# A change to a kernel

A Trainium2 kernel in Tile. Each change is traced through the code before it is run; then its result is given, and at the end why.

## The inputs

From the reference program:

~~~python
D_MODEL = 1024
BATCH = 1
SEQ = 1024
DEPTH = 1
DEC_BATCH = 8
DEC_SEQ = 8
PAST_LEN = 4096
PAGE_SIZE = 128
N_HEADS = 16
N_KV_HEADS = 4
HEAD_DIM = 64
Q_PER_KV = N_HEADS // N_KV_HEADS
ATTN_WIDTH = N_HEADS * HEAD_DIM
KV_WIDTH = N_KV_HEADS * HEAD_DIM
WINDOW = 128
BLOCK = 128
SSM_WIDTH = D_MODEL // 2
SSM_GROUP = 16
SSM_GROUPS = SSM_WIDTH // SSM_GROUP
SSM_STATE = 64
DT_MIN = 1e-3
DT_MAX = 1e-1
D_FF = 2816
IN_WIDTH = ATTN_WIDTH + 2 * KV_WIDTH + SSM_WIDTH + 2 * D_MODEL
SPLIT_POINTS = (
    ATTN_WIDTH,
    ATTN_WIDTH + KV_WIDTH,
    ATTN_WIDTH + 2 * KV_WIDTH,
    ATTN_WIDTH + 2 * KV_WIDTH + SSM_WIDTH,
    ATTN_WIDTH + 2 * KV_WIDTH + SSM_WIDTH + D_MODEL,
)
RMS_EPS = 1e-6
NEG_BIG = -1e30
kernel_name = 'hybrid_swa_sink_s5_macaron_step'
~~~

The reference program's inputs, by name, type and shape:

~~~text
x_prompt: float32 [1, 1024, 1024]
x_sample: float32 [8, 8, 1024]
cache_k_win: float32 [1, 8, 128, 4, 64]
cache_v_win: float32 [1, 8, 128, 4, 64]
state_ssm_re: float32 [1, 8, 32, 64]
state_ssm_im: float32 [1, 8, 32, 64]
ffn_a_norm: float32 [1, 1024]
ffn_a_gate: float32 [1, 1024, 2816]
ffn_a_up: float32 [1, 1024, 2816]
ffn_a_down: float32 [1, 2816, 1024]
mix_norm: float32 [1, 1024]
w_in: float32 [1, 1024, 4096]
attn_sinks: float32 [1, 16]
ssm_lambda_re: float32 [1, 32, 64]
ssm_lambda_im: float32 [1, 32, 64]
ssm_log_dt: float32 [1, 32]
ssm_b_re: float32 [1, 32, 64, 16]
ssm_b_im: float32 [1, 32, 64, 16]
ssm_c_re: float32 [1, 32, 16, 64]
ssm_c_im: float32 [1, 32, 16, 64]
ssm_d: float32 [1, 512]
glu_a: float32 [1, 512, 1024]
glu_b: float32 [1, 512, 1024]
w_out: float32 [1, 1024, 1024]
ffn_b_norm: float32 [1, 1024]
ffn_b_gate: float32 [1, 1024, 2816]
ffn_b_up: float32 [1, 1024, 2816]
ffn_b_down: float32 [1, 2816, 1024]
final_norm: float32 [1024]
~~~

## The kernel

This version passes the check below. Parts that the changes do not touch are left out, as marked.

~~~python
import math
from contextlib import ExitStack
import concourse.bass as bass
import concourse.tile as tile
from concourse import mybir
F32 = mybir.dt.float32
F32R = mybir.dt.float32r
AF = mybir.ActivationFunctionType
OP = mybir.AluOpType
D = 1024
KC = 8
QC = 272
HC = 2 * QC
# ... lines 14 to 16 left out
T = 1088
NB = 43
NG = 32
# ... lines 20 to 55 left out
class Kern:
# ... lines 57 to 60 left out
        s.per = E(tc.tile_pool(name="per", bufs=1))
        s.psum = E(tc.tile_pool(name="psum", bufs=1, space=bass.MemoryType.PSUM))
# ... lines 63 to 65 left out
        s.pending = []
# ... lines 67 to 71 left out
    def bank(s, tag, name):
        return s.psum.tile([128, 512], F32, tag=tag, bufs={"d": 3, "a": 2, "b": 2, "m": 1}[tag], name=name)
    def B(s, shape, name, dt=F32R):
        return s.per.tile(shape, dt, tag="B", bufs=NB, name=name)
    def t(s, name, n=408):
        return s.per.tile([128, n], F32, tag="t", bufs=6, name=name)
    def sm(s, shape, name, dt=F32):
        return s.per.tile(shape, dt, tag="s", bufs=5, name=name)
    def small(s, shape, name, bufs=1):
        return s.per.tile(shape, F32, tag="sm_" + name, bufs=bufs, name=name)
    def dr(s, shape, name):
        return s.dram.tile(shape, F32, name=name)
    def split(s, raw, hi, lo, eng=None):
        s.nc.scalar.activation(hi, raw, AF.Copy)
        (eng or s.nc.vector).tensor_sub(lo, raw, hi.bitcast(F32))
    def mm3(s, ps, ops, every=8, more=False):
        n = 3 * len(ops)
        i = 0
        for wh, wl, xh, xl in ops:
# ... lines 91 to 96 left out
        for _ in range(n):
# ... lines 98 to 105 left out
    def consts(s):
# ... lines 107 to 111 left out
        nc.scalar.activation(one, one, AF.Silu)
        s.id = s.c1[:, C_ID:C_ID + 128]
        s.sgn = s.c1[:, C_SG:C_SG + 1]
        s.gains = s.cst.tile([128, 4, KC], F32, name="gains")
        for i, n in enumerate(("ffn_a_norm", "mix_norm", "ffn_b_norm", "final_norm")):
# ... lines 117 to 127 left out
    def spread(s, c, r, ph):
        ps = s.bank("m", f"rbc{ph}_{c}")
        for i, m in s.tiles_of(c):
            s.nc.tensor.transpose(ps[:, i * 128:i * 128 + m], r[:m, i:i + 1].to_broadcast([m, 128]), s.id[:m, :m])
        return ps
    def h_of(s, c, k, rbc, g, eng=None):
        o, n = CH[c]
        if k not in s.hh:
            s.hh[k], s.hl[k] = s.B([128, T], f"hh{k}"), s.B([128, T], f"hl{k}")
        t = s.t(f"hraw{g}_{c}_{k}")
        s.nc.vector.scalar_tensor_tensor(t[:, :n], s.x[k][:, o:o + n], s.gains[:, g, k:k + 1], rbc[:, :n], op0=OP.mult, op1=OP.mult)
        s.split(t[:, :n], s.hh[k][:, o:o + n], s.hl[k][:, o:o + n], eng or s.nc.gpsimd)
    def hsplit(s, sub, op, raw, eng):
        hi, lo = s.B([128, 4, QC], f"{op}h{sub}"), s.B([128, 4, QC], f"{op}l{sub}")
        s.split(raw, hi, lo, eng)
        s.hop[sub, op] = hi, lo
    def hop_steps(s, sub, R, plain=False):
        V = s.nc.vector
        t = {}
        def get(k):
            return t[k] if k in t else R[k]
        def sum(n, a, b, into):
            def f():
                x = s.B([128, 4, QC], f"{n}raw{sub}", F32) if into is None else get(into)
                V.tensor_sub(x, get(a), get(b))
                t[n] = x
            return f
        def h(n, k):
            return lambda: s.hsplit(sub, n, get(k), V)
        st = [sum("t1", (1, 0), (0, 0), (0, 0)), sum("t2", (1, 1), "t1", None), h("t2", "t2"), h("t1", "t1"),
              sum("t3", (1, 1), (1, 0), (1, 0)), h("t3", "t3"), sum("t4", (0, 1), "t2", "t2"), h("t4", "t4")]
        if not plain:
            st = [h("b11", (0, 0))] + st[:4] + [h("b21", (0, 1))] + st[4:] + [h("b22", (1, 1))]
        return st
    def need_op(s, sub, op):
        while (sub, op) not in s.hop:
            s.pop()
        return s.hop[sub, op]
    def quarters(s, sub):
        return {(e, i): s.B([128, 4, QC], f"raw{e}{i}_{sub}", F32) for e in range(2) for i in range(2)}
    def normed(s, c):
        sub, e = divmod(c - 10, 2)
        o = CH[c][0]
        if e == 0:
            s.R = s.quarters(sub)
        R = s.R
# ... lines 174 to 186 stand in the diff
        xt, w, wr = {}, {}, {}
        def load(i):
            m = 128 if i < 8 else 64
            t = s.B([128, D], f"xt{i}", F32)
            src = s.a["x_prompt"][0, i * 128:(i + 1) * 128, :] if i < 8 else s.a["x_sample"].rearrange("b t d -> (b t) d")
            nc.sync.dma_start(t[:m], src)
            xt[i] = t, m
        def wload(j):
            st = {}
            for n in ("gate", "up"):
                s.wtile(s.a[f"ffn_a_{n}"][0, :, j * 128:(j + 1) * 128], f"{n}c{j}", st, n)
                wr[j, n] = st[n]
                w[j, n] = s.B([128, KC, 128], f"{n}c{j}h"), s.B([128, KC, 128], f"{n}c{j}l")
        def wsplit(j, n, i):
            q = slice(4 * i, 4 * i + 4)
            h, l = w[j, n]
            s.split(wr[j, n][:, q], h[:, q], l[:, q], P)
        for i in range(3):
            load(i)
        wload(0)
        for i in range(3, 5):
            load(i)
        X = [s.B([128, 2, HC], f"x0_{q}", F32) for q in range(4)]
# ... lines 210 to 225 left out
        def tr(ps, c, i, k):
            t, m = xt[i]
            TE.transpose(ps[:, c:c + m], t[:m, k * 128:(k + 1) * 128], s.id[:m, :m])
        T0 = {(0, 0): 0, (0, 1): 2, (1, 0): 4, (1, 1): 6}
        rb, R, bt = {}, {}, {}
        def bc(sub, e):
            i0 = T0[sub, e]
            ps = s.bank("m", f"rbp{sub}{e}")
            for i in range(i0, min(i0 + 3, 9)):
                q, n = grp[i]
                m = xt[i][1]
                TE.transpose(ps[:, (i - i0) * 128:(i - i0) * 128 + m], ms[q][:m, n:n + 1].to_broadcast([m, 128]), s.id[:m, :m])
            o = sub * HC + e * QC - i0 * 128
            rb[sub, e] = ps[:, o:o + QC]
        def raw(sub, e, k):
            if (sub, e, k // 4) not in R:
                R[sub, e, k // 4] = s.B([128, 4, QC], f"raw{e}{k // 4}_{sub}", F32) if sub == 0 else Y[e, k // 4]
            r = R[sub, e, k // 4]
            x = X[k // 2][:, k % 2, e * QC:(e + 1) * QC] if sub == 0 else r[:, k % 4, :]
            V.scalar_tensor_tensor(r[:, k % 4, :], x, s.gains[:, 0, k:k + 1], rb[sub, e], op0=OP.mult, op1=OP.mult)
        def hilo(sub, e, k, lo):
            n = f"b{k // 4 + 1}{e + 1}"
            if (sub, n) not in s.hop:
                s.hop[sub, n] = s.B([128, 4, QC], f"{n}h{sub}"), s.B([128, 4, QC], f"{n}l{sub}")
            h, l = s.hop[sub, n]
            r = R[sub, e, k // 4][:, k % 4, :]
# ... lines 252 to 255 left out
        def spill(sub, q):
            d = s.xd
            if sub == 0:
                nc.sync.dma_start(d[2 * q:2 * q + 2, :, 0:HC].rearrange("k p t -> p k t"), X[q])
            else:
                e, i = divmod(q, 2)
                nc.sync.dma_start(d[4 * i:4 * i + 4, :, HC + e * QC:HC + (e + 1) * QC].rearrange("k p t -> p k t"), Y[e, i])
# ... lines 263 to 277 left out
        s.hop = {}
        ps = [s.bank(t, f"xtr0_{k}") for k, t in enumerate("mdddaabb")]
# ... lines 280 to 304 left out
        hid = {}
        def feed(sub, e):
            out = [lambda: raw(sub, e, 0)]
            for k in range(KC):
                def f(k=k):
                    hilo(sub, e, k, False)
                    if k + 1 < KC:
                        raw(sub, e, k + 1)
                    hilo(sub, e, k, True)
                out.append(f)
# ... lines 315 to 318 left out
        def steps(sub):
            Rq = {(e, i): R[sub, e, i] for e in range(2) for i in range(2)}
            hs[sub] = s.hop_steps(sub, Rq, True)
        def hstep(sub, i):
            return lambda: hs[sub][i]()
        prep = g.prep()
        def nextp():
            next(prep, None)
# ... lines 327 to 329 left out
        todo = {}
        def put(p, *fs):
            todo.setdefault(p, []).extend(fs)
        for k in range(KC - 1):
            put((0, k), f00[k + 2])
        for k in range(KC):
            put((0, k), lambda k=k: xcopy(k, 384, p4[k // 2][:, k % 2 * 256:k % 2 * 256 + 256], A))
        put((0, 1), lambda: wsplit(0, "gate", 1))
        put((0, 2), lambda: wsplit(0, "up", 1), lambda: stats(3))
        put((0, 3), lambda: stats(4), lambda: rstd(1))
        put((0, 7), lambda: bc(0, 1), f01[0], f01[1])
        for k in range(KC - 1):
            put((1, k), f01[k + 2])
        for i, (n, h) in enumerate((("gate", 0), ("up", 0), ("gate", 1), ("up", 1))):
            put((1, 2 * i), lambda n=n, h=h: wsplit(1, n, h))
        for q in range(4):
            put((1, 4 + q), lambda q=q: spill(0, q))
# ... lines 347 to 350 left out
        for k in range(KC):
# ... lines 352 to 359 left out
        for q in range(4):
            put((3, 1), lambda q=q: spill(1, q))
# ... lines 362 to 364 left out
        for k in range(KC - 2):
            put((4, k), f10[k + 3])
        put((4, 7), lambda: bc(1, 1), f11[0], f11[1])
        for k in range(KC - 1):
            put((5, k), f11[k + 2])
        put((4, 0), g.load)
        put((6, 0), lambda: steps(1))
        for i in range(8):
            put((6, i), hstep(1, i))
        for k in range(KC):
# ... lines 375 to 408 stand in the diff
        if m == 0:
            s.sq[c] = s.t(f"sqsum{ph}_{c}")
            nc.scalar.activation(s.sq[c][:, :n], s.x[m][:, o:o + n], AF.Square)
            return
        t = s.t(f"sqt{ph}_{c}_{m}")
        nc.scalar.activation(t[:, :n], s.x[m][:, o:o + n], AF.Square)
        s.sq_flush()
# ... lines 416 to 421 left out
    def norm_steps(s, c, ph, g, raw=None):
        nc = s.nc
        st = {}
        sq = s.sq[c]
        def one():
            ps = s.bank("m", f"ssp{ph}_{c}")
# ... lines 428 to 437 left out
        def h(k):
            s.h_of(c, k, st["rbc"], g)
            if k == KC - 1:
                s.hready = c + 1
        pre = [lambda: None] * 3 + [one] + [lambda: None] * 2 + [two]
        if raw:
            return pre + [lambda k=k: raw(k, st["rbc"]) for k in range(KC)]
        return pre + [lambda k=k: h(k) for k in range(KC)]
    def wtile(s, src, name, st, key):
        r = s.B([128, KC, 128], "r" + name, F32)
        s.nc.sync.dma_start(r, src.rearrange("(k p) f -> p k f", p=128))
        st[key] = r
    def wsplit(s, st, key, shape, name, eng=None):
        hi, lo = s.B(shape, name + "h"), s.B(shape, name + "l")
        s.split(st[key], hi, lo, eng)
        st[key] = hi, lo
    def hops(s, w, c, w2=None):
# ... lines 455 to 466 stand in the diff
        steps = []
        for n in range(N):
            steps += [("P1", n)] + ([("D", n - 1)] if n else []) + [(k, n) for k in ("P6", "P5", "P27")]
        steps.append(("D", N - 1))
        made = {"P1": ("a11",), "D": ("a22", "s4"), "P6": ("s2",), "P5": ("s1",), "P27": ("s3", "a12")}
        def load(n):
            if n >= N:
                return
            j = units[n][0][0]
            st_ = {}
            for w in ("gate", "up"):
                s.wtile(s.a[f"ffn_{ph}_{w}"][0, :, j * 128:(j + 1) * 128], f"{w}{ph}{j}_{n}", st_, w)
            raw[n] = st_["gate"], st_["up"]
# ... lines 480 to 493 left out
        def tasks(i):
# ... lines 495 to 506 left out
            if i + 1 < len(steps):
                kind, n = steps[i + 1]
                if kind in ("P6", "D"):
                    out.append(lambda: sums(kind, n))
            return out
        def prod(ps, n, a, sub, b, more):
            w = ops[n, a]
            bh, bl = s.need_op(sub, b)
            yield from s.mm3(ps[:, :QC], [(w[:, 0, k, :], w[:, 1, k, :], bh[:, k, :], bl[:, k, :]) for k in range(4)], 6, more)
        def half(j, sub):
            if j not in hid:
                hid[j] = s.B([128, T], f"hid{ph}{j}", F32)
            o = sub * HC
            return hid[j][:, o:o + QC], hid[j][:, o + QC:o + HC]
        def p1(n, e):
            j, sub = units[n][e]
            x = s.bank("ab"[n % 2], f"X{ph}{j}_{sub}")
            h1, h2 = half(j, sub)
            st[n, e] = d = {"X": x, "h1": h1, "h2": h2}
            yield from prod(x, n, "a11", sub, "b11", False)
            A.activation(h1, x[:, :QC], AF.Copy)
            yield
        def p6(n, e):
            j, sub = units[n][e]
            d = st[n, e]
            yield from prod(d["X"], n, "s2", sub, "t2", True)
            d["u"] = s.t(f"u{ph}{j}_{sub}")[:, :QC]
            A.activation(d["u"], d["X"][:, :QC], AF.Copy)
            yield
        def p5(n, e):
            j, sub = units[n][e]
            d = st[n, e]
            d["V"] = s.bank("d", f"V{ph}{j}_{sub}")
            yield from prod(d["V"], n, "s1", sub, "t1", False)
            yield
        def p2(n, e):
            j, sub = units[n][e]
            d = st[n, e]
            y = s.bank("d", f"Y{ph}{j}_{sub}")
            yield from prod(y, n, "a12", sub, "b21", False)
            V.tensor_add(d["h1"], d["h1"], y[:, :QC])
            A.activation(d["h1"], d["h1"], AF.Silu)
            yield
        def p7(n, e):
            j, sub = units[n][e]
            d = st[n, e]
            yield from prod(d["X"], n, "s3", sub, "t3", True)
            A.activation(d["h2"], d["V"][:, :QC], AF.Copy)
            V.tensor_add(d["h2"], d["h2"], d["X"][:, :QC])
            yield
        def p4(n, e):
            j, sub = units[n][e]
            d = st[n, e]
            yield from prod(d["X"], n, "a22", sub, "t4", True)
            V.tensor_mul(d["h1"], d["h1"], d["X"][:, :QC])
            yield
        def p3(n, e):
            j, sub = units[n][e]
            d = st[n, e]
            yield from prod(d["V"], n, "s4", sub, "b22", True)
            V.tensor_add(d["u"], d["u"], d["V"][:, :QC])
# ... lines 568 to 574 stand in the diff
            def load(u):
                load(0)
            def prep(u):
                for i in range(-1, LEAD):
                    for f in tasks(i):
                        f()
                        yield
            def main(u):
                s.hop_live = True
                for i, (kind, n) in enumerate(steps):
                    if kind == "P1":
                        load(n + 1)
                    es = range(len(units[n]))
# ... lines 588 to 596 left out
                    for p in parts:
                        for _ in p:
# ... lines 599 to 603 left out
                            yield None if n < N - 1 else "load" if kind in ("P1", "P6") or i < len(steps) - 3 else "open"
                    for f in fs:
                        f()
                s.hop = {}
        return U()
# ... lines 609 to 611 left out
    def d_unit(s, ph, js, last=None):
        nc = s.nc
        stt = {}
        class U:
            st = stt
            def load(u):
                st = u.st
                for j in js:
                    r = s.B([128, D], f"rdown{ph}{j}", F32)
                    nc.sync.dma_start(r, s.a[f"ffn_{ph}_down"][0, j * 128:(j + 1) * 128, :])
                    st[j] = r
                    r = s.B([128, T], f"rhid{ph}{j}", F32)
                    nc.sync.dma_start(r, s.hd[j])
                    s.hid[j] = r
                if js[0] == 0:
                    s.need_x(0)
            def prep(u):
                st = u.st
                eng = s.nc.vector
                for j in js:
                    hi, lo = s.B([128, T], f"hidh{ph}{j}"), s.B([128, T], f"hidl{ph}{j}")
                    s.split(s.hid[j], hi, lo, eng)
                    s.hid[j] = hi, lo
                    yield
                    s.wsplit(st, j, [128, D], f"dn{ph}{j}", eng)
                    yield
            def one(u, m, c):
# ... lines 639 to 641 left out
                ps = s.bank("ddadb"[u.n % 5], f"psd{ph}{js[0]}_{m}_{c}")
                yield from s.mm3(ps[:, :n], [(st[j][0][:, m * 128:(m + 1) * 128], st[j][1][:, m * 128:(m + 1) * 128],
                                              s.hid[j][0][:, o:o + n], s.hid[j][1][:, o:o + n]) for j in js])
                xs = s.need_x(m)[:, o:o + n]
                nc.vector.scalar_tensor_tensor(xs, ps[:, :n], 0.5, xs, op0=OP.mult, op1=OP.add)
            def main(u):
                if last is None:
                    order = [(0, 0), (0, 1), (1, 0), (1, 1), (0, 2), (1, 2)] + [(m, c) for m in range(2, KC) for c in range(3)]
                    for i, (m, c) in enumerate(order):
                        yield from u.one(m, c)
                        if i % 2:
                            yield
                    return
                for c in range(3):
                    for m in range(KC):
                        yield from u.one(m, c)
                        s.sq_add(c, m, last[0])
                        yield
                    s.sq_flush()
                    s.pending += s.norm_steps(c, *last)
        return U()
    def last_unit(s, ph, js):
        nc = s.nc
        V, A, TE = nc.vector, nc.scalar, nc.tensor
        u = s.d_unit(ph, js)
        st = u.st
        xt, rs = {}, {}
        def main():
            rs["g"] = s.B([128, D], "gfin", F32)
            nc.sync.dma_start(rs["g"], s.a["final_norm"].unsqueeze(0).to_broadcast([128, D]))
            def trans(i):
                o, m = i * 128, 128 if i < 8 else 64
                xt[i] = s.B([128, D], f"xf{i}", F32)
                for hf in range(2):
                    ps = s.bank("ab"[hf], f"xft{i}_{hf}")
                    for q in range(4):
                        TE.transpose(ps[:m, q * 128:(q + 1) * 128], s.x[hf * 4 + q][:, o:o + m], s.id)
                    A.activation(xt[i][:m, hf * 512:(hf + 1) * 512], ps[:m], AF.Copy)
            trans(0)
            yield
            for i in range(9):
# ... lines 683 to 687 left out
                for hf in range(2):
                    sl = slice(hf * 512, hf * 512 + 512)
                    ps = s.bank("d", f"psl{i}_{hf}")
                    yield from s.mm3(ps[:m], [(s.hid[j][0][:, o:o + m], s.hid[j][1][:, o:o + m], st[j][0][:, sl], st[j][1][:, sl]) for j in js])
                    V.scalar_tensor_tensor(x[:m, sl], ps[:m], 0.5, x[:m, sl], op0=OP.mult, op1=OP.add)
                    jk = s.sm([128, 512], f"jk{i}_{hf}")
                    A.activation(jk[:m], x[:m, sl], AF.Square, accum_out=two[:m, hf:hf + 1])
                    if hf == 0 and i:
                        out(i - 1)
                    if hf:
# ... lines 698 to 705 left out
        def out(i):
            o, m = i * 128, 128 if i < 8 else 64
            x = xt[i]
            dst = s.o[0][0, o:o + 128, :] if i < 8 else s.o[1].rearrange("b t d -> (b t) d")
            for hf in range(2):
                sl = slice(hf * 512, hf * 512 + 512)
                V.scalar_tensor_tensor(x[:m, sl], x[:m, sl], rs[i][:m], rs["g"][:m, sl], op0=OP.mult, op1=OP.mult)
                (nc.sync, nc.scalar)[hf].dma_start(dst[:, sl], x[:m, sl])
        u.main = main
        return u
    def ssm_setup(s):
        nc, a = s.nc, s.a
        V, A = nc.vector, nc.scalar
        s.tab1, s.tab2, s.tab3 = s.dr([NG, 128, 320], "tab1"), s.dr([NG, 128, 256], "tab2"), s.dr([NG, 128, 256], "tab3")
        kpad = s.dr([16, NG, 256], "kpad")
        prm, ae, inp = s.B([128, 34, 32], "prm", F32), s.B([128, T], "ae", F32), s.B([128, 2, 512], "ssmin", F32)
        s.keep = s.small([128, 3, 32], "keep")
        free = list(range(34))
        def P():
            return prm[:, free.pop(0), :]
# ... lines 726 to 734 stand in the diff
        def load_part(q):
# ... lines 736 to 751 stand in the diff
            nc.tensor.transpose(ps[:, i * 32:(i + 1) * 32], lam[:, i, :], s.id[:32, :32])
        lr, li, dt, mg, ang = P(), P(), P(), P(), P()
        V.tensor_copy(lr, ps[:, 0:32])
        V.tensor_copy(li, ps[:, 32:64])
        yield
        e, c, p0 = P(), P(), P()
        V.memset(e, EULER)
# ... lines 759 to 762 left out
        nc.gpsimd.tensor_tensor(p0, e, ldt, op=OP.pow)
        for _ in range(4):
            yield
        V.scalar_tensor_tensor(c, ldt, ECORR, p0, op0=OP.mult, op1=OP.mult)
# ... lines 767 to 784 left out
        hf, z, s2, c2, sn, cs = P(), P(), P(), P(), P(), P()
        V.tensor_scalar(hf, r, 0.5, None, op0=OP.mult)
        V.tensor_mul(z, hf, hf)
# ... lines 788 to 793 left out
        V.scalar_tensor_tensor(s2, s2, 1.0, hf, op0=OP.add, op1=OP.mult)
        V.tensor_scalar(c2, c2, 1.0, None, op0=OP.add)
        V.scalar_tensor_tensor(sn, s2, 2.0, c2, op0=OP.mult, op1=OP.mult)
# ... lines 797 to 799 left out
        V.tensor_scalar(t8, ang, 8.0, None, op0=OP.mult)
        p8, q8 = turns(t8)
        yield
        V.tensor_scalar(rhi, p8, M14, None, op0=OP.add)
        V.tensor_scalar(rhi, rhi, M14, None, op0=OP.subtract)
# ... lines 805 to 807 left out
        V.scalar_tensor_tensor(c, ld, ECORR, p1, op0=OP.mult, op1=OP.mult)
# ... lines 809 to 822 left out
        den, rd, nr, fr, fi, t1, t2 = hf, z, s2, c2, sn, cs, ang
# ... lines 824 to 828 left out
        V.tensor_scalar(nr, ar, 1.0, None, op0=OP.subtract)
# ... lines 830 to 840 left out
        def bc(x, n):
            return x.unsqueeze(1).to_broadcast([128, n, 32])
# ... lines 843 to 859 left out
        V.tensor_scalar(EI, EI, sg, None, op0=OP.mult)
        V.tensor_scalar(AR, AR, ns, None, op0=OP.mult)
# ... lines 862 to 864 left out
        for q in range(8):
            g0 = 4 * q
            it = inp[:, q % 2, :]
            gs = slice(g0, g0 + 4)
            def coef(x, lo, hi):
                n = hi - lo
                return x[:, lo:hi, gs].rearrange("p t g -> p g t").unsqueeze(3).to_broadcast([128, 4, n, 16])
            def chan(x, n):
                return x.rearrange("p (g c) -> p g c", g=4).unsqueeze(2).to_broadcast([128, 4, n, 16])
            pc = s.bank("m", f"cT{q}")
# ... lines 875 to 881 left out
            V.tensor_mul(W, coef(EI, 0, 8), chan(bsw, 8))
            yield
            V.tensor_add(S, S, W)
            yield
            yield
            pv = s.bank("m", f"vl{q}")
            for g in range(4):
# ... lines 889 to 896 stand in the diff
            yield
# ... lines 898 to 904 stand in the diff
            for g in range(4):
                nc.tensor.matmul(pk[:16, g * 128:(g + 1) * 128], S[:, g, 0, :], C[:, g, 0:8, :].rearrange("p t c -> p (t c)"), start=True, stop=True)
            ks = s.sm([16, 4, 128], f"ks{q}")
            A.activation(ks, pk[:16].rearrange("p (g x) -> p g x", g=4), AF.Copy)
            dg = s.small([16, 4, 16], "dg", 2)
# ... lines 910 to 916 stand in the diff
            yield
# ... lines 918 to 924 stand in the diff
            ph, kk = s.sm([128, 4, 128], f"ph{q}"), s.sm([128, 4, 128], f"kk{q}")
            kc = s.sm([128, 4, 128], f"kc{q}")
            iob = io.unsqueeze(1).to_broadcast([128, 4, 128])
            lo = s.sm([128, 4, 128], f"lo{q}")
            V.tensor_mul(ph, iob, rhi[:, gs].unsqueeze(2).to_broadcast([128, 4, 128]))
            V.tensor_mul(lo, iob, rlo[:, gs].unsqueeze(2).to_broadcast([128, 4, 128]))
            yield
            V.tensor_add(kk, ph, lo)
            V.tensor_scalar(kk, kk, 1.0 / PI2, MAG, op0=OP.mult, op1=OP.add)
            yield
            V.tensor_scalar(kc, kk, MAG, C14, op0=OP.subtract, op1=OP.mult)
            V.tensor_scalar(kk, kk, MAG, PI2 - C14, op0=OP.subtract, op1=OP.mult)
            yield
            V.tensor_sub(ph, ph, kc)
            V.tensor_sub(lo, lo, kk)
            yield
            V.tensor_add(ph, ph, lo)
            V.tensor_scalar(ph, ph, PIC, -PIC, op0=OP.min, op1=OP.max)
            yield
            A.activation(kk, ph, AF.Sin, scale=0.5)
            A.activation(kk, kk, AF.Square)
# ... lines 946 to 956 stand in the diff
        for j in range(4):
            u = s.B([128, 8, 136], f"U{j}", F32)
            for r in range(8):
                s.nc.sync.dma_start(u[r * 16:(r + 1) * 16], s.ud[j * 128:(j + 1) * 128, 7 - r, :].rearrange("(g c) b -> c g b", c=16))
            s.U.append(u)
    def state_load(s):
        nc, a = s.nc, s.a
        s.hz = s.B([128, T], "hz", F32)
# ... lines 965 to 974 left out
    def state_in(s):
        nc = s.nc
        h, z, w = s.h0r
        ps = s.bank("m", "h0T")
        for i in range(4):
            nc.tensor.transpose(ps[:, i * 128:(i + 1) * 128], h[:, i, :], s.id)
        nc.scalar.activation(z[:, :, 0:8], ps[:, 0:256].rearrange("p (b g) -> p g b", g=NG), AF.Copy)
        nc.scalar.activation(w, ps[:, 256:512].rearrange("p (b g) -> p g b", g=NG), AF.Copy)
# ... lines 983 to 986 left out
    def tab_load(s, i):
        g, n = s.batches[i]
        t1, t2, t3 = (s.B([128, n, w], f"tab{x}_{i}", F32) for x, w in ((1, 320), (2, 256), (3, 256)))
        for t, d in ((t1, s.tab1), (t2, s.tab2), (t3, s.tab3)):
            s.nc.sync.dma_start(t, d[g:g + n].rearrange("g p x -> p g x"))
        s.tabs[i] = t1, t2, t3
    def ssm_core(s):
        nc = s.nc
        V, A = nc.vector, nc.scalar
        s.yd = s.dr([128, NG, 136], "yd")
        batches, tabs, load = s.batches, s.tabs, s.tab_load
        st = {}
        def u(g):
            return s.U[g // 8][:, g % 8, :]
        def front(i):
            g, n = batches[i]
            t1, _, t3 = tabs[i]
            pv, pw = s.bank("a", f"sv{i}"), s.bank("b", f"sw{i}")
# ... lines 1005 to 1020 left out
            for j in range(n):
                V.tensor_tensor_scan(G3[:, j, :], s.keep[:, 0, g + j:g + j + 1].to_broadcast([128, 128]), x3[:, j, :], initial=0.0, op0=OP.mult, op1=OP.add)
# ... lines 1023 to 1046 left out
        for _ in range(10):
# ... lines 1048 to 1062 left out
        V = nc.vector
        f = s.fend
        ps = s.bank("m", "endp")
# ... lines 1066 to 1081 left out
        ps = s.bank("m", "ends_p")
# ... lines 1083 to 1090 left out
    def u_unit(s, ms):
        nc = s.nc
        st = {}
        class U:
            def load(u):
                for m in ms:
                    s.wtile(s.a["w_in"][0, :, 1536 + m * 128:1664 + m * 128], f"wu{m}", st, m)
            def prep(u):
                for m in ms:
                    s.wsplit(st, m, [128, KC, 128], f"wu{m}")
                    yield
            def main(u):
                ur = {}
                for c, (o, n) in ((c, CH[c]) for c in CP):
                    s.need_h(c)
                    if ms[-1] == 3:
                        for k in range(3 * c, min(3 * c + 3, KC)):
                            nc.sync.dma_start(s.xd[k], s.x[k])
                    for m in ms:
                        ps = s.bank("d", f"psu_{m}_{c}")
                        yield from s.mm3(ps[:, :n], s.hops(st[m], c))
                        if c == 0:
                            ur[m] = s.B([128, 8, 136], f"ur{m}", F32)
                        dst = ur[m].rearrange("p s b -> p b s")
                        np_ = n if c < 2 else 256
                        nc.scalar.activation(dst[:, 8 + o // 8:8 + (o + np_) // 8, :], ps[:, :np_].rearrange("p (b s) -> p b s", s=8), AF.Copy)
                        if c == 2:
                            nc.scalar.activation(dst[:, 0:8, :], ps[:, 256:320].rearrange("p (b s) -> p b s", s=8), AF.Copy)
                            nc.sync.dma_start(s.ud[m * 128:(m + 1) * 128], ur[m])
                        yield
                if ms[-1] == 3:
                    s.state_load()
                    s.batches, s.tabs = [(g, min(3, NG - g)) for g in range(0, NG, 3)], {}
                    s.tab_load(0)
                    s.tab_load(1)
                    s.load_u()
        return U()
    def kv_unit(s):
        nc = s.nc
        st = {}
        class U:
            def load(u):
                for q in range(4):
                    r = s.B([128, 2, 512], f"rkv{q}", F32)
                    nc.sync.dma_start(r, s.a["w_in"][0, q * 256:(q + 1) * 256, 1024:1536].rearrange("(k p) f -> p k f", p=128))
                    st[q] = r
            def prep(u):
                for q in range(4):
                    s.wsplit(st, q, [128, 2, 512], f"wkv{q}")
                    yield
            def main(u):
                for i in range(9):
                    o, m = i * 128, 128 if i < 8 else 64
                    ps = s.bank("d", f"pskv{i}")
                    yield from s.mm3(ps[:m], [(s.hh[k][:, o:o + m], s.hl[k][:, o:o + m], st[k // 2][0][:, k % 2, :], st[k // 2][1][:, k % 2, :]) for k in range(KC)])
                    kv = s.sm([128, 512], f"kv{i}")
                    nc.scalar.activation(kv[:m], ps[:m], AF.Copy)
                    nc.sync.dma_start(s.kvd[o:o + m], kv[:m])
                    if i == 7:
                        for j in range(2):
                            nc.sync.dma_start(s.o[2 + j][0, 0].rearrange("w g d -> w (g d)"), kv[:, j * 256:(j + 1) * 256])
                    if i == 8:
                        for j in range(2):
                            nc.sync.dma_start(s.o[4 + j][0, :, 120:128].rearrange("b t g d -> b t (g d)"), kv[:m, j * 256:(j + 1) * 256])
                    yield
                for j, n in enumerate(("cache_k_win", "cache_v_win")):
                    nc.sync.dma_start(s.o[4 + j][0, :, 0:120], s.a[n][0, :, 8:128])
        return U()
    def col_unit(s, col, name, evac, end=None):
        st = {}
        class U:
            def load(u):
                s.wtile(s.a["w_in"][0, :, col:col + 128], name, st, 0)
            def prep(u):
                s.wsplit(st, 0, [128, KC, 128], name)
                yield
            def main(u):
                for c, (o, n) in ((c, CH[c]) for c in CP):
                    ps = s.bank("d", f"ps{name}_{c}")
                    yield from s.mm3(ps[:, :n], s.hops(st[0], c))
                    evac(c, o, n, ps)
                    yield
                if end:
                    end()
# ... lines 1175 to 1182 left out
    def ga_unit(s, f):
        def evac(c, o, n, ps):
            A = s.nc.scalar
# ... lines 1186 to 1190 left out
    def q_unit(s, f):
        g, pair = divmod(f, 2)
        def evac(c, o, n, ps):
            A, V = s.nc.scalar, s.nc.vector
# ... lines 1195 to 1239 left out
    def attn_period(s, g):
        nc = s.nc
        V, A, TE = nc.vector, nc.scalar, nc.tensor
        KH, KL = s.B([128, D], f"KH{g}"), s.B([128, D], f"KL{g}")
        for hf in range(2):
# ... lines 1245 to 1310 left out
    def attn_late(s, g, i, sm):
        nc = s.nc
        V, A, TE = nc.vector, nc.scalar, nc.tensor
# ... lines 1314 to 1352 left out
        for _ in range(3):
# ... lines 1354 to 1373 left out
    def attn_sample(s):
        nc, a = s.nc, s.a
        V, A, TE = nc.vector, nc.scalar, nc.tensor
        kn, kc = s.kn, s.kc
        vn, KN = kn[0:64, 512:768], kn[:, 768:1024].rearrange("p (g k) -> p g k", g=4)
        KT, P, PT, Z = {}, {}, {}, {}
        at = s.sm([128, 8, 8, 8], "sat")
# ... lines 1381 to 1429 left out
        ps = s.bank("b", "knT")
# ... lines 1431 to 1472 left out
    def glu_unit(s, m):
        nc = s.nc
        V, A = nc.vector, nc.scalar
        st = {}
        class U:
            def load(u):
                r = s.B([128, 2, 4, 128], f"rglu{m}", F32)
                for i, n in enumerate(("glu_a", "glu_b")):
                    nc.sync.dma_start(r[:, i], s.a[n][0, :, m * 128:(m + 1) * 128].rearrange("(k p) f -> p k f", p=128))
                st[0] = r
                st["ts"], st["m1"] = s.B([128, T], f"tsl{m}", F32), s.B([128, T], f"m1l{m}", F32)
                nc.sync.dma_start(st["ts"], s.tsd[m])
                nc.sync.dma_start(st["m1"], s.m1d[m])
            def prep(u):
                s.wsplit(st, 0, [128, 2, 4, 128], f"wglu{m}")
                g3 = st["m1"][:, D:T].rearrange("p (b t) -> p b t", t=8)
                V.scalar_tensor_tensor(g3, g3, 1.0, s.sat[:, :, m, :], op0=OP.add, op1=OP.mult)
                yield
            def main(u):
                wh, wl = st[0]
                if m % 2 == 0:
                    for i in range(2):
                        s.mh[i, m // 2] = tuple(s.B([128, 2, HC], f"m{p}{i}_{m}") for p in "hl")
                for c in CQ:
                    o, n = CH[c]
                    pb, pa = s.bank("b", f"glb{m}_{c}"), s.bank("a", f"gla{m}_{c}")
                    r = s.t(f"glr{m}_{c}")
                    for i, ps in ((1, pb), (0, pa)):
                        yield from s.mm3(ps[:, :n], [(wh[:, i, k, :], wl[:, i, k, :], s.yh[k][:, o:o + n], s.yl[k][:, o:o + n]) for k in range(4)], 6)
                        if i:
                            A.activation(r[:, :n], ps[:, :n], AF.Tanh, scale=0.5)
                        yield
                    V.scalar_tensor_tensor(r[:, :n], r[:, :n], 1.0, pa[:, :n], op0=OP.add, op1=OP.mult)
                    V.scalar_tensor_tensor(r[:, :n], st["ts"][:, o:o + n], 1.0, r[:, :n], op0=OP.add, op1=OP.mult)
                    V.scalar_tensor_tensor(r[:, :n], r[:, :n], 0.5, st["m1"][:, o:o + n], op0=OP.mult, op1=OP.add)
                    s.split(r[:, :n], *s.merged(m, c))
# ... lines 1509 to 1523 left out
    def x_spill(s):
        for k in range(KC):
            s.nc.sync.dma_start(s.xd[k], s.x[k])
    def wo_unit(s, ms, last=None):
        nc = s.nc
        st = {}
        class U:
            def load(u):
                for m in ms:
                    s.wtile(s.a["w_out"][0, :, m * 128:(m + 1) * 128], f"wo{m}", st, m)
            def prep(u):
                for m in ms:
                    s.wsplit(st, m, [128, KC, 128], f"wo{m}")
                    yield
            def main(u):
                for c in CQ:
                    o, n = CH[c]
                    for m in ms:
                        ps = s.bank("d", f"pso{m}_{c}")
                        wh, wl = st[m]
                        yield from s.mm3(ps[:, :n], [(wh[:, k, :], wl[:, k, :], *s.merged(k, c)) for k in range(KC)])
                        xs = s.x[m][:, o:o + n]
                        nc.vector.scalar_tensor_tensor(xs, ps[:, :n], 0.5, xs, op0=OP.mult, op1=OP.add)
                        s.sq_add(c, m, "o")
                        yield
                    s.sq_flush()
                    if last:
                        last(c)
        return U()
# ... lines 1553 to 1564 left out
    def drain_side(s):
        if s.side is not None:
            for _ in s.side:
                pass
            s.side = None
    def run_units(s, units):
        units = list(units)
        N = len(units)
        loaded = set()
        def load(i):
            if i < N and i not in loaded:
                loaded.add(i)
                units[i].load()
        for i, u in enumerate(units):
            free = not getattr(u, "long", False)
            p = None
            for step, tok in enumerate(u.main()):
                free = free or tok == "open"
                if tok == "load":
                    load(i + 1)
                if free:
                    if p is None:
                        load(i + 1)
                        if not any(getattr(v, "long", False) for v in units[i:i + 2]):
                            load(i + 2)
                        p = units[i + 1].prep() if i + 1 < N else iter(())
                    elif step >= 2:
                        next(p, None)
                s.tick()
            for _ in p:
                pass
            if hasattr(u, "end"):
                u.end()
    def ffn_units(s, ph, last):
# ... lines 1599 to 1604 stand in the diff
        return out
def at(u, before=None, after=None):
    if before:
        main = u.main
        def run():
            before()
            yield from main()
        u.main = run
# ... lines 1613 to 1615 left out
def body(ctx, tc, a, o):
    s = Kern(ctx, tc, a, o)
    s.consts()
    s.ud, s.xd, s.kvd = s.dr([512, 8, 136], "ud"), s.dr([KC, 128, T], "xd"), s.dr([T, 512], "kvd")
    s.tsd, s.m1d = s.dr([KC, 128, T], "tsd"), s.dr([KC, 128, T], "m1d")
    s.hd = s.dr([NFF, 128, T], "hd")
# ... lines 1622 to 1628 left out
        def f():
            s.drain_side()
            s.side, s.rate, s.acc = gen(), rate, -lead
            if lead:
                next(s.side)
        return f
    units = s.ffn_units("a", ("f", 1))
    at(units[1], before=side(s.ssm_setup, 0.5, 12.0))
# ... lines 1637 to 1640 left out
    at(units[-1], before=mix_begin)
    def mix_first():
        s.poprate = 2.0
    units += [at(s.u_unit((0, 1)), before=mix_first), s.u_unit((2, 3)), at(s.kv_unit(), before=side(s.ssm_core, 1.1))]
    gs = [s.gs_unit(m) for m in range(KC)]
    units += gs[:3]
    q = [s.q_unit(f) for f in range(KC)]
    ga = [s.ga_unit(f) for f in range(KC)]
# ... lines 1649 to 1652 left out
    at(q[0], before=attn_begin)
    units += q[:2]
    for g in range(4):
        def period(g=g):
            if g < 3:
                yield from s.attn_period(g)
                return
            yield from s.attn_finish()
            yield from s.attn_sample()
            s.y_load()
            yield from s.attn_period(3)
            yield from s.attn_finish()
            yield from s.y_split()
        blk = [ga[2 * g], ga[2 * g + 1]] + (q[2 * g + 2:2 * g + 4] if g < 3 else gs[3:])
        at(blk[0], before=side(period, 0.8 if g < 3 else 1.3))
        units += blk
    def merge_begin():
        s.drain_side()
    glu = [s.glu_unit(m) for m in range(KC)]
    at(glu[0], before=merge_begin)
    at(glu[6], before=s.x_reload)
    units += glu
    units += [s.wo_unit((m,)) for m in range(5)]
# ... lines 1676 to 1686 left out
def kernel(**inputs):
# ... lines 1688 to 1697 left out
    for i, shape in enumerate(_OUTS):
        outs.append(nc.dram_tensor(f"out_{i}_dram", shape, F32, kind="ExternalOutput").ap())
# ... lines 1700 to 1703 left out
~~~

## The check

Each version is built for the chip and then run in the instruction-level simulator with its race detector on. The run must end, and the outputs must be finite and agree with the reference within bounds. A version can fail by a data race, a semaphore race, a deadlock, NaN or inf, wrong values, a read of memory that it has not written, or a refusal by the build. The simulator fills memory that was never written with NaN and refuses most reads of bytes that still belong to an earlier tile. Tile gives a tile its slot at its first write; tiles of one tag take their slots in the order in which the code first writes them, while other ready work may be reordered; a deadlock over slots is found when the kernel is built. The race detector takes semaphore waits and drains, with what follows from them, as order. Queue order serves between TensorE's matmuls and transposes, except in the row-tile case below; on another engine it does not order a compute instruction's write after an earlier compute instruction's read, whatever the distance. It also counts as data races, when nothing orders them, two engines on one PSUM bank and 32-partition quadrant, reads included; two matmuls from different row tiles of one tiling mode into one bank and quadrant; and two Pool instructions in which different Q7 cores both read or both write the same 16 partitions, the cores being counted from each operand's start partition. A wait on an engine's compute instruction covers its earlier compute instructions. Most reads of SBUF or PSUM bytes last written under another tensor's name are refused, padding included.

## Change 1, to the kernel above

~~~diff
--- before.py
+++ after.py
@@ -174,13 +174,14 @@
         def raw(k, rbc):
             s.nc.vector.scalar_tensor_tensor(R[e, k // 4][:, k % 4, :], s.x[k][:, o:o + QC], s.gains[:, 2, k:k + 1], rbc[:, :QC], op0=OP.mult, op1=OP.mult)
         s.pending += s.norm_steps(c, "o", 2, raw)
+        s.pending += [lambda: s.hsplit(sub, f"b1{e + 1}", R[e, 0], s.nc.vector), lambda: s.hsplit(sub, f"b2{e + 1}", R[e, 1], s.nc.vector)]
+        if sub and e:
+            def spill():
+                s.x_spill()
+                s.x = {}
+            s.pending.append(spill)
         if e:
-            if sub:
-                def spill():
-                    s.x_spill()
-                    s.x = {}
-                s.pending.append(spill)
-            s.pending += s.hop_steps(sub, R)
+            s.pending += s.hop_steps(sub, R, True)
     def start(s, g):
         nc = s.nc
         V, A, TE, P = nc.vector, nc.scalar, nc.tensor, nc.gpsimd
@@ -375,34 +376,13 @@
             for _ in range(2):
                 put((5, k), nextp)
                 put((7, k), nextp)
-        def main():
-            p = 0
-            for sub in range(2):
-                for j in range(2):
-                    for e in range(2):
-                        pg, pu = (s.bank("ab"[p % 2], f"{x}c{j}_{sub}{e}") for x in "gu")
-                        for k in range(KC):
-                            xh, xl = (t[:, k % 4, :] for t in s.hop[sub, f"b{k // 4 + 1}{e + 1}"])
-                            for ps, n in ((pg, "gate"), (pu, "up")):
-                                wh, wl = (t[:, k, :] for t in w[j, n])
-                                for i, (l, r) in enumerate(((wh, xh), (wl, xh), (wh, xl))):
-                                    TE.matmul(ps[:, :QC], l, r, start=k == 0 and i == 0, stop=k == KC - 1 and i == 2)
-                            for f in todo.get((p, k), ()):
-                                f()
-                        if j not in hid:
-                            hid[j] = s.B([128, T], f"hidc{j}", F32)
-                        o = sub * HC + e * QC
-                        h = hid[j][:, o:o + QC]
-                        A.activation(h, pg[:, :QC], AF.Silu)
-                        V.tensor_mul(h, h, pu[:, :QC])
-                        if e:
-                            nc.sync.dma_start(s.hd[j, :, sub * HC:(sub + 1) * HC], hid[j][:, sub * HC:(sub + 1) * HC])
-                        p += 1
-                for n in ("b12",):
-                    del s.hop[sub, n]
-            for _ in prep:
-                pass
-        main()
+        def before(p, k):
+            for f in todo.get((p, k), ()):
+                f()
+        for _ in s.plain("a", w, hid, before):
+            pass
+        for _ in prep:
+            pass
     def sq_add(s, c, m, ph):
         nc = s.nc
         o, n = CH[c]
@@ -455,12 +435,66 @@
         o, n = CH[c]
         h, l = w
         return [(h[:, k, :], l[:, k, :], s.hh[k][:, o:o + n], s.hl[k][:, o:o + n]) for k in range(KC)]
+    def plain(s, ph, w, hid, before=None):
+        TE = s.nc.tensor
+        p = 0
+        for sub in range(2):
+            for j in range(2):
+                for e in range(2):
+                    pg, pu = (s.bank("ab"[p % 2], f"{x}c{ph}{j}_{sub}{e}") for x in "gu")
+                    for k in range(KC):
+                        xh, xl = (t[:, k % 4, :] for t in s.need_op(sub, f"b{k // 4 + 1}{e + 1}"))
+                        for ps, n in ((pg, "gate"), (pu, "up")):
+                            wh, wl = (t[:, k, :] for t in w[j, n])
+                            for i, (l, r) in enumerate(((wh, xh), (wl, xh), (wh, xl))):
+                                TE.matmul(ps[:, :QC], l, r, start=k == 0 and i == 0, stop=k == KC - 1 and i == 2)
+                        if before:
+                            before(p, k)
+                        yield
+                    if j not in hid:
+                        hid[j] = s.B([128, T], f"hidc{ph}{j}", F32)
+                    o = sub * HC + e * QC
+                    h = hid[j][:, o:o + QC]
+                    s.nc.scalar.activation(h, pg[:, :QC], AF.Silu)
+                    s.nc.vector.tensor_mul(h, h, pu[:, :QC])
+                    if e:
+                        s.nc.gpsimd.dma_start(s.hd[j, :, sub * HC:(sub + 1) * HC], hid[j][:, sub * HC:(sub + 1) * HC])
+                    p += 1
+                    yield
+            del s.hop[sub, "b12"]
+    def plain_unit(s, ph):
+        w, wr, hid = {}, {}, {}
+        class U:
+            def load(u):
+                s.hop = {}
+                u.more(0)
+            def more(u, j):
+                st = {}
+                for n in ("gate", "up"):
+                    s.wtile(s.a[f"ffn_{ph}_{n}"][0, :, j * 128:(j + 1) * 128], f"{n}c{ph}{j}", st, n)
+                    wr[j, n] = st[n]
+            def split(u, j, n, i):
+                if not i:
+                    w[j, n] = s.B([128, KC, 128], f"{n}c{ph}{j}h"), s.B([128, KC, 128], f"{n}c{ph}{j}l")
+                q = slice(4 * i, 4 * i + 4)
+                h, l = w[j, n]
+                s.split(wr[j, n][:, q], h[:, q], l[:, q])
+            def prep(u):
+                for i in range(2):
+                    for n in ("gate", "up"):
+                        u.split(0, n, i)
+                        yield
+            def main(u):
+                u.more(1)
+                def before(p, k):
+                    if p == 0 and k in (4, 5, 6, 7):
+                        u.split(1, ("gate", "up")[k % 2], k // 2 - 2)
+                yield from s.plain(ph, w, hid, before)
+        return U()
     def g_stage(s, ph):
         nc = s.nc
         V, A, P = nc.vector, nc.scalar, nc.gpsimd
         units = [[(j, 0), (j, 1)] for j in range(2, NFF)]
-        if ph == "b":
-            units = [[(j, h)] for h in range(2) for j in range(2)] + units
         N = len(units)
         raw, ops, st, hid = {}, {}, {}, {}
         LEAD = 3
@@ -568,7 +602,7 @@
             A.activation(d["u"], d["u"], AF.Silu)
             V.tensor_mul(d["h2"], d["h2"], d["u"])
             o = sub * HC
-            nc.sync.dma_start(s.hd[j, :, o:o + HC], hid[j][:, o:o + HC])
+            nc.gpsimd.dma_start(s.hd[j, :, o:o + HC], hid[j][:, o:o + HC])
             yield
         class U:
             long = True
@@ -726,9 +760,9 @@
         lam = s.sm([32, 2, 128], "lam")
         for i, n in enumerate(("ssm_lambda_re", "ssm_lambda_im")):
             for h in range(2):
-                nc.sync.dma_start(lam[:, i, h * 64:(h + 1) * 64], a[n][0])
+                nc.gpsimd.dma_start(lam[:, i, h * 64:(h + 1) * 64], a[n][0])
         ldt = P()
-        nc.sync.dma_start(ldt, a["ssm_log_dt"].to_broadcast([128, NG]))
+        nc.gpsimd.dma_start(ldt, a["ssm_log_dt"].to_broadcast([128, NG]))
         dT = s.small([16, NG], "dT")
         with nc.allow_non_contiguous_dma(reason="one value per channel"):
             nc.gpsimd.dma_start(dT, a["ssm_d"][0].rearrange("(g c) -> c g", c=16))
@@ -736,16 +770,16 @@
             t = inp[:, q % 2, :]
             g0 = 4 * q
             for dst, hf, n in ((0, 0, "ssm_b_re"), (0, 1, "ssm_b_im"), (64, 0, "ssm_b_im"), (64, 1, "ssm_b_re")):
-                nc.sync.dma_start(t[hf * 64:(hf + 1) * 64, dst:dst + 64].rearrange("n (g c) -> n g c", g=4),
+                nc.gpsimd.dma_start(t[hf * 64:(hf + 1) * 64, dst:dst + 64].rearrange("n (g c) -> n g c", g=4),
                                   a[n][0, g0:g0 + 4].rearrange("g n c -> n g c"))
             for dst, n in ((128, "ssm_c_re"), (192, "ssm_c_im"), (256, "ssm_c_im"), (320, "ssm_c_re")):
-                nc.sync.dma_start(t[0:64, dst:dst + 64], a[n][0, g0:g0 + 4].rearrange("g c n -> (g c) n"))
+                nc.gpsimd.dma_start(t[0:64, dst:dst + 64], a[n][0, g0:g0 + 4].rearrange("g c n -> (g c) n"))
         load_part(0)
         load_part(1)
         z = s.sm([16, 512], "zero")
         nc.gpsimd.memset(z, 0.0)
         for q in range(8):
-            nc.sync.dma_start(kpad[:, 4 * q:4 * q + 4, 0:128], z.rearrange("c (g x) -> c g x", g=4))
+            nc.gpsimd.dma_start(kpad[:, 4 * q:4 * q + 4, 0:128], z.rearrange("c (g x) -> c g x", g=4))
         yield
         ps = s.bank("m", "lamT")
         for i in range(2):
@@ -889,8 +923,8 @@
                 nc.tensor.transpose(pv[:, g * 128:(g + 1) * 128], S[:, g].rearrange("p s c -> p (s c)"), s.id)
             vl = s.sm([128, 4, 128], f"vls{q}")
             A.activation(vl, pv.rearrange("p (g x) -> p g x", g=4), AF.Copy)
-            nc.sync.dma_start(s.tab1[gs, :, 0:128].rearrange("g p x -> p g x"), vl)
-            nc.sync.dma_start(s.tab1[gs, :, 128:192].rearrange("g p x -> p g x"), vl[:, :, 0:64])
+            nc.gpsimd.dma_start(s.tab1[gs, :, 0:128].rearrange("g p x -> p g x"), vl)
+            nc.gpsimd.dma_start(s.tab1[gs, :, 128:192].rearrange("g p x -> p g x"), vl[:, :, 0:64])
             yield
             C, W = s.sm([128, 4, 9, 16], f"C{q}"), s.sm([128, 4, 9, 16], f"W2{q}")
             V.tensor_mul(C, coef(AR, 0, 9), chan(cc, 9))
@@ -898,7 +932,7 @@
             V.tensor_mul(W, coef(AI, 0, 9), chan(csw, 9))
             yield
             V.tensor_add(C, C, W)
-            nc.sync.dma_start(s.tab1[gs, :, 192:320].rearrange("g p x -> p g x"), C[:, :, 1:9, :].rearrange("p g t c -> p g (t c)"))
+            nc.gpsimd.dma_start(s.tab1[gs, :, 192:320].rearrange("g p x -> p g x"), C[:, :, 1:9, :].rearrange("p g t c -> p g (t c)"))
             yield
             yield
             pk = s.bank("m", f"k{q}")
@@ -910,7 +944,7 @@
             V.tensor_mul(dg, s.id[0:16, 0:16].unsqueeze(1).to_broadcast([16, 4, 16]), dT[:, gs].unsqueeze(2).to_broadcast([16, 4, 16]))
             yield
             V.tensor_add(ks[:, :, 0:16], ks[:, :, 0:16], dg)
-            nc.sync.dma_start(kpad[:, gs, 128:256], ks)
+            nc.gpsimd.dma_start(kpad[:, gs, 128:256], ks)
             yield
             C2, W = s.sm([128, 4, 8, 16], f"D{q}"), s.sm([128, 4, 8, 16], f"W3{q}")
             V.tensor_mul(C2, coef(AI, 1, 9), chan(cc, 8))
@@ -918,7 +952,7 @@
             V.tensor_mul(W, coef(AR, 1, 9), chan(csw, 8))
             yield
             V.tensor_sub(C2, C2, W)
-            nc.sync.dma_start(s.tab2[gs, :, 0:128].rearrange("g p x -> p g x"), C2.rearrange("p g t c -> p g (t c)"))
+            nc.gpsimd.dma_start(s.tab2[gs, :, 0:128].rearrange("g p x -> p g x"), C2.rearrange("p g t c -> p g (t c)"))
             yield
             if q + 2 < 8:
                 load_part(q + 2)
@@ -946,11 +980,11 @@
             A.activation(ph, ph, AF.Sin, scale=ns)
             yield
             V.tensor_scalar(kk, kk, -2.0, 1.0, op0=OP.mult, op1=OP.add)
-            nc.sync.dma_start(s.tab3[gs, :, 0:128].rearrange("g p x -> p g x"), kk)
-            nc.sync.dma_start(s.tab3[gs, :, 128:256].rearrange("g p x -> p g x"), ph)
+            nc.gpsimd.dma_start(s.tab3[gs, :, 0:128].rearrange("g p x -> p g x"), kk)
+            nc.gpsimd.dma_start(s.tab3[gs, :, 128:256].rearrange("g p x -> p g x"), ph)
             yield
         for r in range(8):
-            nc.sync.dma_start(s.tab2[:, r * 16:(r + 1) * 16, 128:256].rearrange("g c x -> c g x"), kpad[:, :, 16 + 16 * r:144 + 16 * r])
+            nc.gpsimd.dma_start(s.tab2[:, r * 16:(r + 1) * 16, 128:256].rearrange("g c x -> c g x"), kpad[:, :, 16 + 16 * r:144 + 16 * r])
         yield
     def load_u(s):
         s.U = []
@@ -1599,6 +1633,8 @@
         s.hid = {}
         cuts = (0, 2, 5, 8, 11, 14, 17, 19, 22)
         out = [s.g_stage(ph)]
+        if ph == "b":
+            out.insert(0, s.plain_unit(ph))
         js = [tuple(range(a, b)) for a, b in zip(cuts, cuts[1:])]
         out += [s.d_unit(ph, j) for j in js[:-1]]
         out.append(s.d_unit(ph, js[-1], last) if last else s.last_unit(ph, js[-1]))
~~~

### Trace

1. The hunks in order.
   - `normed`: queues `hsplit` of b1x/b2x per `e`, moves the spill after them, and uses `hop_steps(..., True)`. Tag B.
   - `start`: its inline loop becomes `s.plain("a", ...)`.
   - `plain` and `plain_unit` are new: PSUM tags a and b, tag B for weights and `hidc`, a Pool-queue store to `s.hd`.
   - `g_stage`: phase b loses its four single-half units, so `units` starts at j=2. The `s.hd` store moves to `nc.gpsimd`.
   - `ssm_setup`: loads and table stores move from `nc.sync` to `nc.gpsimd`.
   - `ffn_units`: inserts `plain_unit` at index 0 for phase b.

2. Operand names. `hsplit(sub, f"b1{e + 1}", R[e, 0])` gives b11 from R[0,0] and b12 from R[1,0]; `b2{e + 1}` gives b21 from R[0,1] and b22 from R[1,1]. `plain` reads `f"b{k // 4 + 1}{e + 1}"`: k=0, e=1 is b12, and k=7, e=0 is b21. The names agree.

3. In-place sums. Does t1 overwrite R[0,0], or t3 overwrite R[1,0], before the b split? The list order is norm steps, b splits, spill, then `hop_steps`, and b11/b21 were queued with e=0. The pending list is consumed through `s.pop()`, so the splits come first in program order, and Tile's tracking holds each overwrite behind its earlier reader. The lambdas close over one call's `sub`, `e` and `R`, so late binding is harmless.

4. `s.hop = {}` in `plain_unit.load`. Could it erase live splits? `run_units` loads a unit whose predecessor is not `long` at the latest at the first step of that predecessor's main, and `wo_unit` calls `last(c)` only after a whole column pass. If `last` is `normed` on the final wo unit (lines 1676 to 1686 are left out), the reset precedes every b-phase split.

5. The plain loop. p runs 0 to 7; `pg` and `pu` take both buffers of tag a on even p and of tag b on odd p. Each holds 272 fp32, 1088 B of a 2048 B bank. Every accumulation has `start` at k=0, i=0 and `stop` at k=7, i=2; gate and up have separate banks, so the `has_written` clearing that the Trainium skill's PSUM page describes cannot cross groups. ScalarE and VectorE read after the last matmul through Tile's waits.

6. Hidden activations. j=0 and j=1 each write four quarters of `hidc`; after e=1 a 544-column half goes to `s.hd[j]`. `d_unit` reads `s.hd[j]` for all columns, and both halves are written in sub 0 and sub 1. `g_stage` covers j from 2 on, so every j has one writer.

7. Queue moves. The Trainium skill's DMA page says the same queue does not order two DMAs and that a completion semaphore does; Tile makes those waits for DRAM and SBUF tiles, on Pool as on SP. There is no transpose and no PSUM operand, and SWDGE accepts these strided forms. `kpad`, `tab1`, `tab2`, `tab3` and `s.hd` keep their names and bytes. This closes.

8. Unit order. `at(units[1], before=...)` acts on phase a, where nothing is inserted, so units[1] is still the first d unit. In phase b the plain unit is not `long`; from its first step `p = units[i + 1].prep()` is `g_stage.prep`, and from step 2 one prep entry runs per yield.

9. Tag B has `NB = 43` slots. Which tiles are held at sub 1, e=1, k=4, where raw first writes R[1,1]? In pending order before it stand all of sub 0's operands (b11, b21, b12, b22, t1 to t4, hi and lo: 16) and sub 1's b11, b21 (4).
   - R of sub 1: 4.
   - x: 8 tiles, if the omitted lines keep them in tag B, since the raws read `s.x[k]` and `s.x = {}` comes only in the spill.
   - Plain weights j=0: 4, read again in p=4 and p=5.
   - g's raw gate and up: 2, loaded at the last wo unit because neither it nor the plain unit is `long`.
   - Sum: 16+4+4+8+4+2 = 38.

10. Plain's own tiles. `more(1)` adds 2 raw at entry; the splits at p=0, k=4 and k=5 add 4, and the raws can be released after k=6 and k=7. `hidc` j=0 adds 1 at the end of p=0. So a raw written before k=4 sees 40, around k=6 sees 42 to 44, and after p=0 sees 43, before any g operand tile that prep has written.

11. Where do the c=13 raws fall? `normed` for the last column is queued at the end of the last wo unit; k=4 is the twelfth entry of its list (7 pre, then raw 0 to 4), so it lies inside plain's main unless forced. Not counting entries of earlier lists that are still pending, at one pop a step it is near step 12, in p=1; at two, near step 6. By step 12 `run_units` has asked prep for about 10 entries, by step 6 for about 5. Lines 480 to 506 hide how many tiles those make, but prep exists to make the first operands such as a11 and s2.

12. Can later work free slots? x needs the e=1 raws, which need the slot. b12 needs p=1 and p=3; p=3 needs the tag b banks of p=1, and p=1's `tensor_mul`, which reads `pu`, comes after R[1,1] on VectorE in this order. The j=0 weights wait for p=5, which needs sub 1. g operands wait for g's main. The mh and wo tiles do free themselves and are not in the sum. With more than 43 held, nothing in the set can end: a circular wait.

13. The old order. Previously phase b had neither the 8 plain weight tiles nor b12 hi/lo, and sub 1's b11 and b21 were split only after the spill. Phase a's `start` schedules its `put` entries by hand and brings prep in at p=5 and p=7, so its fit does not carry over.

14. Weighing. Values, banks and queue moves close at steps 2 to 7. What remains is slot pressure in tag B: 42 to 44 held plus g operands against 43, with x waiting on the tile that needs a slot. The margin depends on the hidden pop rate and prep contents: a fast rate would fit, a rate of one or two does not appear to. The forecast is a slot deadlock found at the build, with moderate confidence.

Verdict before the run: it deadlocks (chance of passing: 45 in 100).

### Result

The version deadlocked.

~~~text
DeadlockException: Deadlock detected!
Tile s2b0_16957 (needed by I-16958, InstActivation from kernel.py::535) is waiting for a slot of tag 'B' of pool 'per' (bufs=43); all of that tag's slots are held by a11b0_16905, b11h0_16607, b11h1_16907, b11l0_16608, b11l1_16908, b12h0_16725, b12l0_16726, b21h0_16623, b21h1_16911, b21l0_16624, b21l1_16912, b22h0_16741, b22l0_16742, gatecb0h_16435, gatecb0l_16436, gatecb1h_16928, gatecb1l_16929, raw00_1_16747, raw01_1_16748, rgateb2_0_16412, rgatecb1_16877, rupb2_0_16414, rupcb1_16879, t1h0_16774, t1l0_16775, t2h0_16762, t2l0_16763, t3h0_16790, t3l0_16791, t4h0_16804, t4l0_16805, upcb0h_16448, [cut]
Tile gcb1_00_17084 (needed by I-17086, InstMatmult from kernel.py::450) is waiting for a slot of tag 'a' of pool 'psum' (bufs=2); all of that tag's slots are held by gcb0_00_16881, ucb0_00_16882.
If the tiles on a line above must be live at the same time, raise bufs= for their tag or give some of them another tag.
  line 1736, in kernel: with tile.TileContext(nc) as tc, ExitStack() as ctx:
~~~

## Trying a fix

Steps 9, 10 and 14 found it: 43 tag B slots. Prep's a11b0, rgateb2_0 and rupb2_0 join both operand sets and plain's weights; s2b0 finds none, while hidcb0, which would free gcb0_00 and ucb0_00, comes later. Prep must wait for plain's end, and x must spill sooner.

~~~diff
--- before.py
+++ after.py
@@ -175,5 +175,4 @@
             s.nc.vector.scalar_tensor_tensor(R[e, k // 4][:, k % 4, :], s.x[k][:, o:o + QC], s.gains[:, 2, k:k + 1], rbc[:, :QC], op0=OP.mult, op1=OP.mult)
         s.pending += s.norm_steps(c, "o", 2, raw)
-        s.pending += [lambda: s.hsplit(sub, f"b1{e + 1}", R[e, 0], s.nc.vector), lambda: s.hsplit(sub, f"b2{e + 1}", R[e, 1], s.nc.vector)]
         if sub and e:
             def spill():
@@ -181,4 +180,5 @@
                 s.x = {}
             s.pending.append(spill)
+        s.pending += [lambda: s.hsplit(sub, f"b1{e + 1}", R[e, 0], s.nc.vector), lambda: s.hsplit(sub, f"b2{e + 1}", R[e, 1], s.nc.vector)]
         if e:
             s.pending += s.hop_steps(sub, R, True)
@@ -466,4 +466,5 @@
         w, wr, hid = {}, {}, {}
         class U:
+            long = True
             def load(u):
                 s.hop = {}
@@ -491,4 +492,5 @@
                         u.split(1, ("gate", "up")[k % 2], k // 2 - 2)
                 yield from s.plain(ph, w, hid, before)
+                yield "open"
         return U()
     def g_stage(s, ph):
~~~

With `long` and a final "open", no g tile enters tag B before plain ends, so the stuck point holds about 40. R[1,0], R[1,1] and hidcb0, less the two weight raws, give 41; the earlier spill then frees eight x tiles before four split tiles come. The second half's t tiles peak near 42 or 43. The margin is thin, rests on a likely pop rate of two, and later faults may have been hidden. Chance of passing: 73 in 100.

The patched version passed the check.

The pass shows that the deadlock is gone in the checked build; the patched version was not run on a chip. It cures the order by gating `g_stage` behind plain: in code order its load no longer stands before plain's steps, nor its prep among them. The try's "both operand sets" is too wide: of sub 1 the message lists only b11 and b21, hi and lo. No run tested either half of the patch alone, so the need for the earlier spill is not proven. The forecast's x tiles, pop rate and counts rest partly on left-out lines, and the pass confirms none of them.

## Why change 1 failed

The rule that decides for `hidcb0` is that tiles of one tag are first written in code order: a request from prep stands ahead of every tile of its tag that plain first writes later. `run_units` starts that prep from the third step of any unit that is not `long`. Before the change `g_stage` led phase b, so its prep had neither b12 nor plain's weights beside it, and phase a's `start` still places prep by hand.

On a chip. The build stops while the instructions are being ordered, so no program exists and nothing reaches a chip.

The trace in hindsight. Steps 8 to 10 held the deciding facts: no `long`, prep from step 2, and a tag-B count near 43. Step 9's "g's raw gate and up: 2" is confirmed by the message.

The blocked tile was misplaced. Step 14's "x waiting on the tile that needs a slot" takes R[1,1] as the tile in want of a slot, while the message names an operand from prep. Step 12 did not follow p=0's banks to `hidcb0`; the message's second wait leads there.

Steps 4, 9 and 11 rested on left-out lines (where x lives, how `last` is wired, the pop rate), and step 14's "a fast rate would fit" is a guess, not run.

To carry over. When a unit with its own operand tiles is put before one that prepares early, check from which step the scheduler starts the next unit's load and prep, and whether those tiles take slots ahead of tiles the current unit must still write.
